# A change to a kernel

A Trainium2 kernel in Tile for eight cores. Each change is traced through the code before it is run; then its result is given, and at the end why.

## The inputs

From the reference program:

~~~python
D_MODEL = 1024
BATCH = 1
SEQ = 1024
DEPTH = 1
D_MIX = D_MODEL
D_HGRN = D_MIX // 2
D_CONV = D_MIX - D_HGRN
HGRN_HEAD_DIM = 128
HGRN_HEADS = D_HGRN // HGRN_HEAD_DIM
CHUNK = 64
CONV_WIDTH = 31
CONV_PAD = CONV_WIDTH // 2
N_IN = 5 * D_HGRN + 2 * D_CONV
PEER_HEADS = 8
PEER_KEYS = 128
PEER_EXPERTS = PEER_KEYS * PEER_KEYS
PEER_TOPK = 16
PEER_DKEY = 256
PEER_HALF = PEER_DKEY // 2
PEER_BLOCK = 128
EPS = 1e-6
kernel_name = 'hgrn2_conformer_peer_hybrid_encoder'
_drawn_inputs = setup_float32
def setup_float32(seed: int = 0) -> dict:
    key = jax.random.key(0)
    ks = jax.random.split(key, 24)
    nrm = jax.random.normal
    f32 = jnp.float32
    Dm = D_MODEL
    return {
        'x': nrm(ks[0], (BATCH, SEQ, Dm), f32),
        'c': nrm(ks[1], (BATCH, Dm), f32),
        'ada_w': nrm(ks[2], (DEPTH, Dm, 6 * Dm), f32) * (0.5 * Dm ** -0.5),
        'ada_b': nrm(ks[3], (DEPTH, 6 * Dm), f32) * 0.02,
        'norm_mix_g': 1.0 + 0.05 * nrm(ks[4], (DEPTH, Dm), f32),
        'w_in': nrm(ks[5], (DEPTH, Dm, N_IN), f32) * Dm ** -0.5,
        'lb_gamma_fwd': 0.1 * nrm(ks[6], (DEPTH + 1, D_HGRN), f32),
        'lb_gamma_bwd': 0.1 * nrm(ks[7], (DEPTH + 1, D_HGRN), f32),
        'hgrn_norm_g': 1.0 + 0.05 * nrm(ks[8], (DEPTH, D_HGRN), f32),
        'conv_w': nrm(ks[9], (DEPTH, CONV_WIDTH, D_CONV), f32) * CONV_WIDTH ** -0.5,
        'conv_b': 0.02 * nrm(ks[10], (DEPTH, D_CONV), f32),
        'conv_ln_g': 1.0 + 0.05 * nrm(ks[11], (DEPTH, D_CONV), f32),
        'conv_ln_b': 0.02 * nrm(ks[12], (DEPTH, D_CONV), f32),
        'w_out': nrm(ks[13], (DEPTH, D_MIX, Dm), f32) * D_MIX ** -0.5,
        'norm_ffn_g': 1.0 + 0.05 * nrm(ks[14], (DEPTH, Dm), f32),
        'peer_wq': nrm(ks[15], (DEPTH, Dm, PEER_HEADS * PEER_DKEY), f32) * Dm ** -0.5,
        'peer_keys1': nrm(ks[16], (DEPTH, PEER_KEYS, PEER_HALF), f32) * PEER_HALF ** -0.5,
        'peer_keys2': nrm(ks[17], (DEPTH, PEER_KEYS, PEER_HALF), f32) * PEER_HALF ** -0.5,
        'peer_u': nrm(ks[18], (DEPTH, PEER_EXPERTS, Dm), f32) * Dm ** -0.5,
        'peer_v': nrm(ks[19], (DEPTH, PEER_EXPERTS, Dm), f32),
        'final_ada_w': nrm(ks[20], (Dm, 2 * Dm), f32) * (0.5 * Dm ** -0.5),
        'final_ada_b': 0.02 * nrm(ks[21], (2 * Dm,), f32),
        'final_norm_g': 1.0 + 0.05 * nrm(ks[22], (Dm,), f32),
    }
def setup_float32(seed=0):
    import zlib
    import numpy as np
    out = dict(_drawn_inputs(seed))
    spreads = {}
    factors = {'norm_mix_g': 2.798,
     'lb_gamma_fwd': 8.0,
     'lb_gamma_bwd': 8.0,
     'hgrn_norm_g': 3.813,
     'conv_b': 16.163,
     'conv_ln_g': 11.946,
     'conv_ln_b': 29.683,
     'norm_ffn_g': 3.073}
    for name, (base, spread) in spreads.items():
        noise = np.random.default_rng([zlib.crc32(name.encode()), seed]).standard_normal(out[name].shape)
        drawn = base * np.exp(spread * noise) if base else spread * noise
        out[name] = __import__('jax').numpy.asarray(drawn.astype(out[name].dtype))
    for name, factor in factors.items():
        out[name] = (out[name] * factor).astype(out[name].dtype)
    return out
def setup_inputs():
    return {k: jnp.asarray(v).astype(jnp.bfloat16) for k, v in setup_float32(0).items()}
~~~

## The kernel

This version passes the check below. Parts that the changes do not touch are left out, as marked.

~~~python
import numpy as np
import ml_dtypes
import concourse.bass as bass
import concourse.tile as tile
from concourse import mybir
from concourse.kernels.custom_comms.mesh import tile_mesh_einops_device
F32 = mybir.dt.float32
BF = mybir.dt.bfloat16
I32 = mybir.dt.int32
ALU = mybir.AluOpType
ACT = mybir.ActivationFunctionType
AX = mybir.AxisListType
ALL = ("core_a", "core_b", "hbm")
RG = [list(range(8))]
D = 1024
EPS = 1e-6
SCALE = 120000.0
BASEQ = 512.0
def input_shard_spec():
    return {
        "peer_u": (None, ALL, None),
        "peer_v": (None, ALL, None),
        "ada_w": (None, None, ALL),
        "ada_b": (None, ALL),
        "final_ada_w": (None, ALL),
        "final_ada_b": (ALL,),
    }
def kernel(tc, ins, outs):
# ... lines 29 to 50 left out
    fin_d = nc.inline_tensor(fin_np.astype(ml_dtypes.bfloat16), "fin_c")
# ... lines 52 to 62 left out
    with es:
        persist = es.enter_context(tc.sbuf_pool(name="persist", bufs=1))
        psA = es.enter_context(tc.psum_pool(name="psA", bufs=1))
        psT = es.enter_context(tc.psum_pool(name="psT", bufs=2))
        def pa(name):
            return psA.tile([128, 512], F32, tag="a", name=name, bufs=4)
        def pt(name):
            return psT.tile([128, 1024], BF, tag="t", name=name)
        def pf2(name):
            return psA.tile([128, 2048], BF, tag="f", name=name, bufs=1)
        POOL, PE, DVE, SCA = (mybir.EngineType.Pool, mybir.EngineType.PE, mybir.EngineType.DVE, mybir.EngineType.Activation)
        ident = persist.tile([128, 128], BF, name="ident")
        flags = persist.tile([128, 4], F32, name="flags")
        cmask = persist.tile([128, 128], I32, name="cmask")
        ones = persist.tile([128, 128], BF, name="ones")
        nc.vector.memset(ones[:], 1.0)
        epsb = persist.tile([128, 1], F32, name="epsb")
        nc.vector.memset(epsb[:], EPS)
        mhalf = persist.tile([128, 8], F32, name="mhalf")
        nc.vector.memset(mhalf[:], -0.5)
        uT = persist.tile([128, 16, 8, 128], BF, name="uT")
        h2f = persist.tile([128, 1024], F32, name="h2f")
        h2r = persist.tile([128, 8, 128], F32, name="h2r")
        g2bc = persist.tile([128, 1024], BF, name="g2bc")
        hn2T = [persist.tile([128, 4, 128], BF, name=f"hn2T{a}") for a in range(2)]
        iotai = persist.tile([128, 128], I32, name="iotai")
        keysT = persist.tile([128, 2, 128], BF, name="keysT")
# ... lines 90 to 93 left out
        def rsqrt(dst, src):
            n, w = src.shape
            nc.gpsimd.tensor_scalar(dst, src, EPS, None, ALU.add)
            nc.gpsimd.tensor_tensor(dst, dst, mhalf[0:n, 0:w], ALU.pow)
        def rsqrt_dve(dst, src):
            n, w = src.shape
            v, y, u = [fp.tile([128, 8], F32, name="nt", tag=f"nt{j}")[0:n, 0:w] for j in range(3)]
            nc.vector.tensor_scalar(v, src, EPS, None, ALU.add)
            nc.vector.tensor_scalar(u.bitcast(I32), v.bitcast(I32), 1, None, ALU.logical_shift_right)
            nc.vector.tensor_scalar(y.bitcast(I32), u.bitcast(I32), -1.0, float(0x5f3759df), ALU.mult, ALU.add)
            for it in range(3):
                nc.vector.tensor_mul(u, y, y)
                nc.vector.tensor_mul(u, u, v)
                nc.vector.tensor_scalar(u, u, -0.5, 1.5, ALU.mult, ALU.add)
                nc.vector.tensor_mul(dst if it == 2 else y, y, u)
        def rsqrt_act(dst, src):
            n = src.shape[0]
            nc.scalar.activation(dst, src, ACT.Ln, bias=epsb[0:n])
            nc.scalar.activation(dst, dst, ACT.Exp, scale=-0.5)
        smask = fp.tile([128, 512], BF, name="smask")
# ... lines 114 to 116 left out
        two = fp.tile([128, 128], BF, name="two")
# ... lines 118 to 120 left out
        vecc = fp.tile([8, 128], BF, name="vecc")
        veca = fp.tile([8, 128], BF, name="veca")
        vecb = fp.tile([12, 128], BF, name="vecb")
        vec2 = fp.tile([32, 128], BF, name="vec2")
        def vload(eng, tl, row, ap, n):
            eng.dma_start(out=tl[row:row + n, :], in_=ap.rearrange("(k p) -> k p", p=128))
        perm = fp.tile([128, 128], BF, name="perm")
        nc.sync.dma_start(out=perm[:], in_=perm_d[bass.ds(dirn, 1), :, :].rearrange("a p f -> (a p) f"))
        adaw = persist.tile([128, 8, 768], BF, name="adaw", tag="w16", bufs=3)
        fadaw = fp.tile([128, 8, 256], BF, name="fadaw", tag="h3")
        xs = persist.tile([128, 8, 1024], BF, name="xs", tag="w16", bufs=3)
# ... lines 132 to 136 left out
        pay = fp.tile([128, 8], F32, name="pay")
# ... lines 138 to 142 left out
        gath = persist.tile([128, 8, 8], F32, name="gath")
# ... lines 144 to 149 left out
        cw = fp.tile([124, 128], BF, name="cw")
# ... lines 151 to 155 left out
        kuT = fp.tile([128, 16, 128], BF, name="kuT")
        nc.gpsimd.memset(kuT[:], 0.0)
        sT = fp.tile([128, 8, 128], BF, name="sT", tag="r1")
# ... lines 159 to 161 left out
        def warm(n, rhs):
            wt = pa("warm")
            for _ in range(n):
                nc.tensor.matmul(wt[:], lhsT=ones[:], rhs=rhs, start=True, stop=True)
        colc = fp.tile([128, 8], F32, name="colc")
        tp = pf2("tpv")
        nc.tensor.transpose(tp[:, 0:8], vecc[:], ident[0:8, 0:8])
        nc.vector.tensor_copy(colc[:], tp[:, 0:8])
        csig = fp.tile([128, 8], F32, name="csig")
        nc.scalar.activation(csig[:], colc[:], ACT.Sigmoid)
        cact = fp.tile([128, 8], BF, name="cact")
        nc.vector.tensor_mul(cact[:], csig[:], colc[:])
        cola = fp.tile([128, 8], F32, name="cola")
        ps = pa("mv")
# ... lines 176 to 183 left out
        tp = pf2("tpa")
# ... lines 185 to 191 left out
        modC = persist.tile([128, 64], F32, name="modC")
        xT = persist.tile([128, 8, 8, 128], BF, name="xT", tag="w16", bufs=3)
        junk = fp.tile([128, 1024], BF, name="junk", tag="e4")
        junk2 = fp.tile([128, 1024], BF, name="junk2", tag="r5")
        ssx = [fp.tile([128, 2], F32, name=f"ssx{j}") for j in range(4)]
        rsx = [fp.tile([128, 2], F32, name=f"rsx{j}") for j in range(4)]
        def square(i):
            acc = ssx[i // 2][:, i % 2:i % 2 + 1]
            if i in (2, 3):
                nc.vector.tensor_tensor_reduce(junk2[:], xs[:, i, :], xs[:, i, :], 1.0 / D, 0.0, ALU.mult, ALU.add, acc)
            else:
                nc.scalar.activation(junk[:], xs[:, i, :], ACT.Square, scale=1.0 / 32, accum_out=acc)
        def xscale(i):
            for b in range(2):
                nc.vector.tensor_scalar(xs[:, i + b, :], xs[:, i + b, :], rsx[i // 2][:, b:b + 1], None, ALU.mult)
        def xtr(i):
            tp = pt("tpx")
            for k in range(8):
                nc.tensor.transpose(tp[:, k * 128:(k + 1) * 128], xs[:, i, k * 128:(k + 1) * 128], perm[:])
            return tp
        def xevac(i, tp, eng):
            eng(xT[:, i, :, :], tp[:].rearrange("p (k t) -> p k t", k=8))
        dgs = []
        for j in range(2):
            dg = persist.tile([128, 2, 31, 128], BF, name=f"dgm{j}", tag="w16", bufs=3)
            dgs.append(dg)
        def build_dg(m, a, b):
            W, n = slice(a, b), b - a
            nc.gpsimd.affine_select(out=dgs[m // 2][:, m % 2, W, :],
                                    in_=cwv[:, m, W].unsqueeze(2).broadcast_to([128, n, 128]),
                                    pattern=[[0, n], [-1, 128]], compare_op=ALU.is_equal, fill=0.0, base=0,
                                    channel_multiplier=1)
        square(0)
        wh = fp.tile([128, 3, 8, 128], BF, name="wh", tag="wh")
        xo = fp.tile([128, 1024], BF, name="xo")
        xh = fp.tile([32, 1024], BF, name="xh", tag="e3")
# ... lines 228 to 239 left out
        keys = fp.tile([128, 2, 128], BF, name="keys")
# ... lines 241 to 247 left out
        cwT = fp.tile([128, 124], BF, name="cwT")
        tp = pf2("tpc")
        nc.tensor.transpose(tp[:, 0:124], cw[:], ident[0:124, 0:124])
        warm(4, smask[:])
        col = fp.tile([128, 12], F32, name="col")
# ... lines 253 to 265 left out
        A1 = fp.tile([128, 8], F32, name="A1")
        nc.vector.scalar_tensor_tensor(A1[:], modC[:, 8:16], 1.0, col[:, 0:8], ALU.add, ALU.mult)
        wgc = persist.tile([128, 8, 1536], BF, name="wgc", tag="wgc")
# ... lines 269 to 274 left out
        un0 = persist.tile([128, 4, 1024], BF, name="un0", tag="ws")
# ... lines 276 to 278 left out
        B1b = fp.tile([128, 8], BF, name="B1b")
# ... lines 280 to 288 left out
        lbd = fp.tile([128, 4], F32, name="lbd")
        lb = fp.tile([128, 1], F32, name="lb")
        omlb = fp.tile([128, 1], F32, name="omlb")
        nomlb = fp.tile([128, 1], F32, name="nomlb")
# ... lines 293 to 303 left out
        wz = fp.tile([128, 8, 128], BF, name="wz", tag="bba")
        wqs = fp.tile([128, 8, 128], BF, name="wqs", tag="bbb")
# ... lines 306 to 310 left out
        def zproj(hf):
            ps = pzs[hf] = pa("pz")
            for k in range(8):
                nc.tensor.matmul(ps[:], lhsT=wz[:, k, :], rhs=xT[:, hf * 4:hf * 4 + 4, k, :], start=(k == 0), stop=(k == 7))
# ... lines 315 to 320 left out
        wv = fp.tile([128, 8, 128], BF, name="wv", tag="c1")
        bz = fp.tile([128, 4], F32, name="bz")
        ps = pa("pb1")
# ... lines 324 to 328 left out
        sso = fp.tile([128, 4], F32, name="sso")
        nc.gpsimd.memset(sso[:], 1.0)
        hoT = fp.tile([128, 8, 160], BF, name="hoT")
        ab = fp.tile([128, 2, 8, 2], F32, name="ab")
# ... lines 333 to 337 left out
        HS = [slice(0, 512), slice(512, 1024)]
        g1bc = fp.tile([128, 1024], BF, name="g1bc")
        g1d = fp.tile([128, 8, 128], BF, name="g1d", tag="abc")
        g1p = []
        def spread(hf):
            ps = pa("pbc")
            for kk in range(4):
                nc.tensor.matmul(ps[:, kk * 128:(kk + 1) * 128], lhsT=ones[:], rhs=g1d[:, hf * 4 + kk, :], start=True, stop=True)
            g1p.append(ps)
        def sso_squares():
            nc.scalar.activation(junk[:], xo[:], ACT.Square, scale=1.0 / 32, accum_out=sso[:, 0:1])
            nc.scalar.activation(junk[0:32, :], xh[:], ACT.Square, scale=1.0 / 32, accum_out=sso[0:32, 1:2])
            rsqrt(sso[:, 2:4], sso[:, 0:2])
        sg = fp.tile([128, 1024], F32, name="sg", tag="h1")
        qz = fp.tile([128, 1024], F32, name="qz", tag="h3")
        kf = fp.tile([128, 1024], BF, name="kf", tag="r5")
        logf = fp.tile([128, 1024], F32, name="logf", tag="h2")
        for hf in range(2):
# ... lines 356 to 366 left out
        for hf in range(2):
# ... lines 368 to 371 left out
        bvt = fp.tile([128, 128], BF, name="bvt")
        ps = pa("pb2")
# ... lines 374 to 378 left out
        xnm = fp.tile([128, 1024], BF, name="xnm", tag="bba")
        xnh = fp.tile([32, 1024], BF, name="xnh", tag="r2")
        nc.vector.tensor_scalar(xnm[:], xo[:], sso[:, 2:3], None, ALU.mult)
        nc.vector.tensor_scalar(xnh[:], xh[:], sso[0:32, 3:4], None, ALU.mult)
        vv = fp.tile([128, 8, 128], BF, name="vv", tag="r4")
        def values(hf):
            ps = pa("pv")
            for i in range(4):
                o = ps[:, i * 128:(i + 1) * 128]
                for k in range(8):
                    nc.tensor.matmul(o, lhsT=xT[:, hf * 4 + i, k, :], rhs=wv[:, k, :], start=(k == 0), stop=False)
                nc.tensor.matmul(o, lhsT=two[:], rhs=bvt[:], start=False, stop=True)
            return ps
        def vcopy(hf, ps):
            nc.scalar.copy(vv[:, hf * 4:(hf + 1) * 4, :], ps[:].rearrange("p (i t) -> p i t", i=4))
        bb = fp.tile([128, 1024], F32, name="bb", tag="bb2")
        def scan_b(hf):
            nc.vector.tensor_tensor_scan(bb[:, HS[hf]], smask[:], logf[:, HS[hf]], 0.0, ALU.mult, ALU.add)
        def queries_mm(hf):
            ps = pa("pq")
            for k in range(8):
                nc.tensor.matmul(ps[:], lhsT=wqs[:, k, :], rhs=xT[:, hf * 4:hf * 4 + 4, k, :], start=(k == 0), stop=(k == 7))
            return ps
        qh = fp.tile([128, 1024], F32, name="qh")
        def queries_act(hf, ps):
            nc.scalar.activation(qz[:, HS[hf]], ps[:], ACT.Tanh, scale=0.5, bias=bz[:, 2:3])
            nc.scalar.activation(qh[:, HS[hf]], ps[:], ACT.Identity, scale=0.5, bias=bz[:, 2:3])
        def queries_mul(hf):
            nc.vector.scalar_tensor_tensor(qf[:, HS[hf]], qz[:, HS[hf]], 1.0, qh[:, HS[hf]], ALU.add, ALU.mult)
        abc = fp.tile([128, 128, 8], F32, name="abc", tag="abc")
        zz = fp.tile([128, 3, 16, 64], BF, name="zz", tag="wh")
        b3 = bb[:].rearrange("p (n c) -> p n c", c=64)
        bm = fp.tile([128, 16, 64], F32, name="bm", tag="h2")
        bl = fp.tile([128, 16, 64], F32, name="bl", tag="h1")
        e1 = fp.tile([128, 1024], BF, name="e1", tag="e1")
        e2 = fp.tile([128, 1024], BF, name="e2", tag="e2")
        e3 = fp.tile([128, 1024], BF, name="e3", tag="e3")
        e4 = fp.tile([128, 1024], BF, name="e4", tag="e4")
# ... lines 417 to 419 left out
        an = [fp.tile([128, 8], F32, name=f"an{j}") for j in range(2)]
# ... lines 421 to 424 left out
        def mk_bl(hf, eng):
            eng.tensor_tensor(bl[:, N8[hf], :], b3[:, N8[hf], 63:64].broadcast_to([128, 8, 64]), b3[:, N8[hf], :], ALU.subtract)
        def mk_bm(hf, eng):
            eng.tensor_tensor(bm[:, N8[hf], :], b3[:, N8[hf], :], b3[:, N8[hf], 31:32].broadcast_to([128, 8, 64]), ALU.subtract)
        def exp_state(hf):
            nc.scalar.activation(e4[:, HS[hf]], blf[:, HS[hf]], ACT.Exp)
            nc.scalar.activation(an[hf][:], b3[:, N8[hf], 63], ACT.Exp)
        def exp_1(hf):
            nc.scalar.activation(e1[:, HS[hf]], bmf[:, HS[hf]], ACT.Exp)
        def exp_2(hf):
            nc.scalar.activation(e2[:, HS[hf]], bmf[:, HS[hf]], ACT.Exp, scale=-1.0)
        def exp_3(hf):
            nc.scalar.activation(e3[:, HS[hf]], bb[:, HS[hf]], ACT.Exp)
        def mk_ku(hf):
            nc.vector.tensor_mul(ku[:, HS[hf]], kf[:, HS[hf]], e4[:, HS[hf]])
        def tr_ku(hf):
            tp = pt("tku")
            for i in range(4):
                nc.tensor.transpose(tp[:, i * 128:(i + 1) * 128], ku[:, hf * 512 + i * 128:hf * 512 + (i + 1) * 128], ident[:])
            return tp
        def cp_ku(hf, tp):
            for par in range(2):
                P = slice(64 * par, 64 * par + 64)
                nc.scalar.copy(kuT[P, hf * 8 + par:hf * 8 + 8:2, :], tp[P, 0:512].rearrange("p (i t) -> p i t", i=4))
        def mk_abc(hf):
            nc.gpsimd.tensor_copy(abc[:, :, 1:8], an[hf][:, 1:8].unsqueeze(1).broadcast_to([128, 128, 7]))
        def updates(hf):
            pu = psA.tile([128, 128, 8], F32, name="pu", tag="f", bufs=1)
            for j in range(8):
                n = hf * 8 + j
                for b in range(2):
                    V = slice(64 * b, 64 * b + 64)
                    nc.tensor.matmul(pu[:, V, j], lhsT=kuT[:, n, :], rhs=vv[:, n // 2, V], start=True, stop=True)
            return pu
        def scan_s(hf, pu):
            if hf == 1:
                nc.vector.scalar_tensor_tensor(pu[:, :, 0], Sb0[:].rearrange("p (d n) -> p d n", n=8)[:, :, 7], an[1][:, 0:1],
                                               pu[:, :, 0], ALU.mult, ALU.add)
            nc.vector.tensor_tensor_scan((Sb0, Sb1)[hf][:], abc[:].rearrange("p d n -> p (d n)"),
                                         pu[:].rearrange("p d n -> p (d n)"), 0.0, ALU.mult, ALU.add)
        def mk_rel(hf):
            H, N = HS[hf], N8[hf]
            nc.vector.tensor_mul(qr[:, H], qf[:, H], e1[:, H])
            nc.vector.tensor_mul(zz[:, 0, N, 0:32], kf3[:, N, 0:32], e23[:, N, 0:32])
            nc.vector.tensor_mul(zz[:, 1, N, 32:64], kf3[:, N, 32:64], e23[:, N, 32:64])
            nc.vector.tensor_copy(zz[:, 2, N, 32:64], qr3[:, N, 32:64])
        def mk_qe(hf):
            nc.vector.tensor_mul(qe[:, HS[hf]], qf[:, HS[hf]], e3[:, HS[hf]])
        def scores_mm(hf):
            ps = pa("psc")
            for i in range(4):
                t = hf * 4 + i
                kr1, kr2, qr2 = [zz[:, j, 2 * t:2 * t + 2, :].rearrange("p n c -> p (n c)") for j in range(3)]
                nc.tensor.matmul(ps[:, i * 128:(i + 1) * 128], lhsT=kr1,
                                 rhs=qr[:, t * 128:(t + 1) * 128], start=True, stop=False)
                nc.tensor.matmul(ps[:, i * 128:(i + 1) * 128], lhsT=kr2, rhs=qr2, start=False, stop=True)
            return ps
        def scores_mask(hf, ps):
            nc.vector.copy_predicated(sT[:, hf * 4:(hf + 1) * 4, :], cmask[:].unsqueeze(1).broadcast_to([128, 4, 128]), ps[:].rearrange("p (i t) -> p i t", i=4))
        def outputs(hf, eng):
            ps = pa("po")
            for i in range(4):
                t = hf * 4 + i
                nc.tensor.matmul(ps[:, i * 128:(i + 1) * 128], lhsT=vv[:, t, :], rhs=sT[:, t, :], start=True, stop=False)
                for j in range(0 if t else 1, 2):
                    n = 2 * t + j
                    nc.tensor.matmul(ps[:, i * 128 + j * 64:i * 128 + (j + 1) * 64], lhsT=SbS[(n - 1) // 8][:, :, (n - 1) % 8],
                                     rhs=qe[:, n * 64:(n + 1) * 64], start=False, stop=(j == 1))
            for i in range(4):
                t = hf * 4 + i
                eng(osend[:, bass.ds(dirn * (7 - 2 * t) + t, 1), :].rearrange("p a t -> p (a t)"), ps[:, i * 128:(i + 1) * 128])
        sgate = fp.tile([128, 4, 128], F32, name="sgate", tag="qh")
        gs = fp.tile([128, 4, 128], F32, name="gs", tag="c1")
        hc = [fp.tile([128, 160], BF, name=f"hc{m}") for m in range(4)]
        cy = fp.tile([128, 4, 128], F32, name="cy", tag="bb2")
        cyb = fp.tile([128, 4, 128], BF, name="cyb")
        def gate_mm(ps, ms):
            for m in ms:
                for k in range(8):
                    nc.tensor.matmul(ps[:, m * 128:(m + 1) * 128], lhsT=wg[:, k, m * 128:(m + 1) * 128],
                                     rhs=hoT[:, k, 16:144], start=(k == 0), stop=(k == 7))
        def gate_act(ps):
            nc.scalar.activation(gs[:], ps[:].rearrange("p (m t) -> p m t", m=4), ACT.Tanh, scale=0.5)
        def gate_mul(ps):
            nc.vector.scalar_tensor_tensor(sgate[:], gs[:], 1.0, ps[:].rearrange("p (m t) -> p m t", m=4), ALU.add, ALU.mult)
        def conv_in_mm(m):
            pz = pa("pca")
            for k in range(8):
                nc.tensor.matmul(pz[:, 160:320], lhsT=wc[:, k, 512 + m * 128:512 + (m + 1) * 128],
                                 rhs=hoT[:, k, :], start=(k == 0), stop=(k == 7))
            for k in range(8):
                nc.tensor.matmul(pz[:, 0:160], lhsT=wc[:, k, m * 128:(m + 1) * 128],
                                 rhs=hoT[:, k, :], start=(k == 0), stop=(k == 7))
            return pz
        def conv_in_mul(m, pz):
            csg = fp2.tile([128, 160], F32, name="csg")
            nc.scalar.activation(csg[:], pz[:, 160:320], ACT.Tanh, scale=0.5)
            nc.vector.scalar_tensor_tensor(hc[m][:], csg[:], 1.0, pz[:, 0:160], ALU.add, ALU.mult)
        def conv(m):
            pc = pa("pcv")
            for w in range(31):
                nc.tensor.matmul(pc[:, 0:128], lhsT=dgs[m // 2][:, m % 2, w, :], rhs=hc[m][:, w + 1:w + 129],
                                 start=(w == 0), stop=(w == 30))
            nc.scalar.activation(cyb[:, m, :], pc[:, 0:128], ACT.Identity, bias=col2[:, 20 + m:21 + m])
            nc.scalar.activation(cy[:, m, :], pc[:, 0:128], ACT.Identity, bias=col2[:, 20 + m:21 + m])
# ... lines 530 to 537 left out
        nc.scalar.preload_act_table_set("exp_and_others")
        tpo = pt("tpo")
        for k in range(8):
            nc.tensor.transpose(tpo[:, k * 128:(k + 1) * 128], xnm[:, k * 128:(k + 1) * 128], ident[:])
        tph = pf2("tph")
        for k in range(8):
            nc.tensor.transpose(tph[:, k * 32:(k + 1) * 32], xnh[:, k * 128:(k + 1) * 128], ident[0:32, 0:32])
        pq0 = queries_mm(0)
        tp0 = tr_ku(0)
# ... lines 547 to 561 left out
        Sb0 = fp.tile([128, 1024], BF, name="Sb0", tag="r3")
        Sb1 = fp.tile([128, 1024], BF, name="Sb1", tag="h3")
        SbS = [s_[:].rearrange("p (d n) -> p d n", n=8) for s_ in (Sb0, Sb1)]
        hal = fp.tile([128, 8, 32], F32, name="hal")
        hal4 = hal[:].rearrange("p k (a b) -> p k a b", b=16)
        abb = [ab[:, j].unsqueeze(3).broadcast_to([128, 8, 2, 16]) for j in range(2)]
        nc.vector.tensor_tensor(hal4, tph[:, 0:256].rearrange("p (k a b) -> p k a b", k=8, b=16), abb[0], ALU.mult)
        nc.vector.tensor_tensor(hoT[:].rearrange("p k (a b) -> p k a b", b=16)[:, :, 0::9, :], hal4, abb[1], ALU.add)
        for k in range(8):
            nc.vector.tensor_scalar(hoT[:, k, 16:144], tpo[:, k * 128:(k + 1) * 128], A1[:, k:k + 1], B1[:, k:k + 1], ALU.mult, ALU.add)
        qf = fp.tile([128, 1024], BF, name="qf", tag="r2")
        queries_mul(0)
# ... lines 574 to 600 left out
        osend = fp.tile([128, 8, 128], BF, name="osend", tag="r5")
        outputs(0, nc.scalar.copy)
        pz1 = conv_in_mm(1)
        conv_in_mul(1, pz1)
        pg = pa("pg")
        gate_mm(pg, range(4))
        gate_act(pg)
# ... lines 608 to 612 left out
        wo = persist.tile([128, 8, 1024], BF, name="wo", tag="w16", bufs=3)
        for a in range(2):
            nc.sync.dma_start(out=wo[:, a * 4:(a + 1) * 4, :], in_=w_out[a * 512:(a + 1) * 512, :].rearrange("(k p) c -> p k c", p=128))
        orecv = fp.tile([128, 8, 128], BF, name="orecv", tag="r2")
        tile_mesh_einops_device(tc, orecv[:], osend[:], rearrange="R p S t -> S p R t", replica_groups=RG)
        build_dg(3, 16, 31)
        nc.gpsimd.iota(iotai[:], [[1, 128]], base=0, channel_multiplier=0)
        def u_transpose(c, act):
            un = un0[:, c, :] if c < 4 else un1[:, c - 4, :]
            tp = pt("tu")
            for k in range(8):
                nc.tensor.transpose(tp[:, k * 128:(k + 1) * 128], un[:, k * 128:(k + 1) * 128], ident[:])
            eng = nc.scalar.copy if act else nc.vector.tensor_copy
            eng(uT[:, c, :, :], tp[:].rearrange("p (k t) -> p k t", k=8))
        col2 = fp.tile([128, 32], F32, name="col2")
        tp = pt("tpc")
        nc.tensor.transpose(tp[:, 0:32], vec2[:], ident[0:32, 0:32])
        conv_in_mul(2, pz2)
        gate_mul(pg)
# ... lines 632 to 634 left out
        fng = persist.tile([128, 8], F32, name="fng")
        nc.vector.tensor_copy(fng[:], col2[:, 8:16])
        hng = fp.tile([128, 4], F32, name="hng")
        nc.vector.tensor_scalar(hng[:], col2[:, 16:20], 0.5, None, ALU.mult)
        hgb = fp.tile([128, 8], F32, name="hgb")
        nc.vector.tensor_scalar(hgb[:], col2[:, 24:32], 0.5, None, ALU.mult)
        A2 = fp.tile([128, 8], F32, name="A2")
        nc.vector.scalar_tensor_tensor(A2[:], modC[:, 32:40], 1.0, col2[:, 0:8], ALU.add, ALU.mult)
        pz3 = conv_in_mm(3)
        conv_in_mul(3, pz3)
# ... lines 645 to 647 left out
        of = fp.tile([128, 4, 128], F32, name="of", tag="h1")
        osq = fp.tile([128, 4, 128], BF, name="osq", tag="r1")
        oT = fp.tile([128, 8, 128], BF, name="oT", tag="e1")
        ol = fp.tile([128, 512], F32, name="ol", tag="h2")
        for m in range(4):
            nc.vector.tensor_add(of[:, m, :], orecv[:, m, :], orecv[:, 4 + m, ::-1])
        wqt = [persist.tile([128, 8, 1024], BF, name=f"wq{j}", tag="w16", bufs=3) for j in range(2)]
        un1 = persist.tile([128, 12, 1024], BF, name="un1", tag="wgc")
        def load_wq(j):
            nc.vector.tensor_copy(wqt[j][0:1, 0, 0:1], of[0:1, 0, 0:1])
            nc.sync.dma_start(out=wqt[j][:], in_=wq[:, j * 1024:(j + 1) * 1024].rearrange("(k p) c -> p k c", p=128))
        def load_un1(b):
            nc.sync.dma_start(out=un1[:, 6 * b:6 * b + 6, :],
                              in_=ins["peer_u"][0][512 + 768 * b:1280 + 768 * b, :].rearrange("(c p) d -> p c d", p=128))
        nc.vector.tensor_copy(un1[0:1, 0, 0:1], of[0:1, 0, 0:1])
# ... lines 663 to 665 left out
        conv(1)
        pon = pa("pon")
        nc.tensor.matmul(pon[:], lhsT=ones[:], rhs=osq[:].rearrange("p m t -> p (m t)"), start=True, stop=True)
        nc.scalar.preload_act_table_set("natural_log_exp_and_others")
        rsqrt_act(ol[:], pon[:])
# ... lines 671 to 676 left out
        for j in range(2):
            tp = pt("tpk")
            nc.tensor.transpose(tp[:, 0:128], keys[:, j, :], ident[:])
            nc.vector.tensor_copy(keysT[:, j, :], tp[:, 0:128])
        conv(3)
        load_wq(1)
        load_un1(1)
        pm = pa("pmu")
        for m in range(4):
            nc.tensor.matmul(pm[:, 0:128], lhsT=ones[:], rhs=cyb[:, m, :], start=(m == 0), stop=(m == 3))
        pmix = [pa("pmix0"), pa("pmix1")]
        for hf in range(2):
            nc.tensor.matmul(pmix[hf][:], lhsT=ident[:], rhs=xo[:, HS[hf]], start=True, stop=False)
        cd = fp.tile([128, 4, 128], F32, name="cd", tag="r3")
        nc.vector.scalar_tensor_tensor(cd[:], pm[:, 0:128].unsqueeze(1).broadcast_to([128, 4, 128]), -1.0 / 512, cy[:],
                                       ALU.mult, ALU.add)
        csq = fp.tile([128, 4, 128], BF, name="csq", tag="r5")
        nc.scalar.activation(csq[:], cd[:], ACT.Square, scale=512.0 ** -0.5)
        u_transpose(0, 0)
        pv2 = pa("pvar")
        for m in range(4):
            nc.tensor.matmul(pv2[:, 0:128], lhsT=ones[:], rhs=csq[:, m, :], start=(m == 0), stop=(m == 3))
        crs = fp.tile([128, 128], F32, name="crs")
        rsqrt_act(crs[:], pv2[:, 0:128])
        nc.scalar.preload_act_table_set("exp_and_others")
        for hf in range(2):
# ... lines 703 to 705 left out
        cs = fp.tile([128, 4, 128], F32, name="cs", tag="e2")
        for m in range(4):
            nc.scalar.activation(cs[:, m, :], cd[:, m, :], ACT.Tanh, scale=hgb[:, m:m + 1], bias=hgb[:, 4 + m:5 + m])
        cl = fp.tile([128, 4, 128], F32, name="cl", tag="c1")
        for m in range(4):
            nc.vector.tensor_scalar(cl[:, m, :], cd[:, m, :], hgb[:, m:m + 1], hgb[:, 4 + m:5 + m], ALU.mult, ALU.add)
        for a in range(2):
            M = slice(2 * a, 2 * a + 2)
            nc.vector.scalar_tensor_tensor(oT[:, 4 + 2 * a:6 + 2 * a, :], cs[:, M, :], 1.0, cl[:, M, :], ALU.add, ALU.mult)
        nc.scalar.preload_act_table_set("natural_log_exp_and_others")
        for c in (1, 2):
            u_transpose(c, 0)
        ss2 = fp.tile([128, 4], F32, name="ss2")
        junk = fp.tile([128, 1024], BF, name="junk", tag="r2")
        for hf in range(2):
            for k in (4, 5):
                nc.tensor.matmul(pmix[hf][:], lhsT=oT[:, k, :], rhs=wo[:, k, HS[hf]], start=False, stop=False)
        for hf in range(2):
            for k in (6, 7):
                nc.tensor.matmul(pmix[hf][:], lhsT=oT[:, k, :], rhs=wo[:, k, HS[hf]], start=False, stop=(k == 7))
            nc.scalar.activation(junk[:, HS[hf]], pmix[hf][:], ACT.Square, scale=1.0 / 32, accum_out=ss2[:, hf:hf + 1])
        nc.vector.tensor_scalar(ss2[:, 2:3], ss2[:, 0:1], EPS, None, ALU.add)
        for c in (3, 4):
            u_transpose(c, 0)
        nc.scalar.activation(ss2[:, 3:4], ss2[:, 1:2], ACT.Ln, bias=ss2[:, 2:3])
        nc.scalar.activation(ss2[:, 3:4], ss2[:, 3:4], ACT.Exp, scale=-0.5)
        hnb = [fp.tile([128, 512], BF, name=f"hnb{j}", tag=f"e{3 + j}") for j in range(2)]
        nc.vector.tensor_scalar(hnb[0][:], pmix[0][:], ss2[:, 3:4], None, ALU.mult)
        nc.scalar.activation(hnb[1][:], pmix[1][:], ACT.Copy, scale=ss2[:, 3:4])
        th2 = [pt("th2a"), pt("th2b")]
        for k in range(8):
            nc.tensor.transpose(th2[k // 4][:, k % 4 * 128:(k % 4 + 1) * 128], hnb[k // 4][:, k % 4 * 128:(k % 4 + 1) * 128], ident[:])
        for k in range(4):
            nc.vector.tensor_scalar(hn2T[0][:, k, :], th2[0][:, k * 128:(k + 1) * 128], A2[:, k:k + 1], modC[:, 24 + k:25 + k], ALU.mult, ALU.add)
            nc.scalar.activation(hn2T[1][:, k, :], th2[1][:, k * 128:(k + 1) * 128], ACT.Identity, scale=A2[:, 4 + k:5 + k],
                                 bias=modC[:, 28 + k:29 + k])
        for hf in range(2):
            nc.vector.tensor_copy(h2f[:, HS[hf]], pmix[hf][:])
        for q in range(8):
            nc.sync.dma_start(out=h2r[:, q, :], in_=h2f[q * 16:(q + 1) * 16, :].rearrange("a (j c) -> a j c", j=8))
        for c in range(5, 10):
            u_transpose(c, 1)
        f0.__exit__(None, None, None)
        hall = persist.tile([128, 2, 8, 4, 128], BF, name="hall", tag="w16", bufs=3)
        for hf in range(2):
            tile_mesh_einops_device(tc, hall[:, hf], hn2T[hf][:], repeat="R p k t -> S p R k t", replica_groups=RG)
        qa = tc.manual_schedule(engines={PE, SCA})
        qa.__enter__()
        skey = persist.tile([128, 16, 128], F32, name="skey", tag="ws")
        def queries(m4):
            ps = pa("pqy")
            for j in range(4):
                m = m4 * 4 + j
                for k in range(8):
                    nc.tensor.matmul(ps[:, j * 128:(j + 1) * 128], lhsT=wqt[m // 8][:, k, (m % 8) * 128:(m % 8 + 1) * 128],
                                     rhs=hn2T[k // 4][:, k % 4, :], start=(k == 0), stop=(k == 7))
            qTb = fp2.tile([128, 512], BF, name="qTb")
            nc.scalar.copy(qTb[:], ps[:])
            return qTb
        def key_scores(m4, qTb):
            ps2 = pa("psy")
            for j in range(4):
                m = m4 * 4 + j
                nc.tensor.matmul(ps2[:, j * 128:(j + 1) * 128], lhsT=qTb[:, j * 128:(j + 1) * 128],
                                 rhs=keysT[:, m % 2, :], start=True, stop=True)
            nc.vector.scalar_tensor_tensor(
                skey[:, m4 * 4:(m4 + 1) * 4, :].bitcast(I32), ps2[:].rearrange("p (j n) -> p j n", j=4).bitcast(I32),
                -128, iotai[:].unsqueeze(1).broadcast_to([128, 4, 128]), ALU.bitwise_and, ALU.bitwise_or)
# ... lines 774 to 780 left out
        for a in range(2):
            vt = persist.tile([128, 8, 1024], BF, name=f"vt{a}", tag="w16", bufs=3)
            nc.gpsimd.tensor_copy(vt[0:1, 0, 0:1], hall[0:1, 1, 0, 0, 0:1])
            nc.sync.dma_start(out=vt[:], in_=ins["peer_v"][0][a * 1024:(a + 1) * 1024, :].rearrange("(c p) d -> p c d", p=128))
            vts.append(vt)
        front.close()
        pp = es.enter_context(tc.sbuf_pool(name="peer", bufs=1, reuse_waits="tile"))
        pp2 = es.enter_context(tc.sbuf_pool(name="peer2", bufs=2, reuse_waits="tile"))
        Ag = pp.tile([128, 16, 8, 8, 16], BF, name="Ag")
        tops = pp.tile([128, 16, 16], F32, name="tops")
        for m in range(16):
            tmp = pp2.tile([128, 128], F32, name="tmp")
            nc.vector.max(tops[:, m, 0:8], skey[:, m, :])
            nc.vector.match_replace(tmp[:], tops[:, m, 0:8], skey[:, m, :], -3e38)
            nc.vector.max(tops[:, m, 8:16], tmp[:])
        t4 = tops[:].rearrange("p (h s) j -> p h s j", s=2)
        rng = pp.tile([128, 16], F32, name="rng")
        nc.vector.tensor_sub(rng[:], tops[:, :, 0], tops[:, :, 15])
        r2 = rng[:].rearrange("p (h s) -> p h s", s=2)
        rs = pp.tile([128, 8], F32, name="rs")
        nc.vector.tensor_add(rs[:], r2[:, :, 0], r2[:, :, 1])
        nc.vector.tensor_scalar(rs[:], rs[:], 1e-30, 1.0 / SCALE, ALU.max, ALU.mult)
        ri = pp.tile([128, 8], F32, name="ri")
        nc.vector.reciprocal(ri[:], rs[:])
        ids = pp.tile([128, 16, 16], I32, name="ids")
        nc.vector.tensor_scalar(ids[:], tops[:].bitcast(I32), 127, None, ALU.bitwise_and)
        dif = pp.tile([128, 16, 16], F32, name="dif")
        nc.vector.tensor_tensor(dif[:], tops[:], tops[:, :, 15:16].broadcast_to([128, 16, 16]), ALU.subtract)
        qi = pp.tile([128, 16, 16], I32, name="qi")
        nc.vector.tensor_tensor(dif[:].rearrange("p (h s) j -> p h (s j)", s=2),
                                dif[:].rearrange("p (h s) j -> p h (s j)", s=2),
                                ri[:].unsqueeze(2).broadcast_to([128, 8, 32]), ALU.mult)
        nc.vector.tensor_scalar(qi[:], dif[:], BASEQ / 2, None, ALU.add)
        pk = pp.tile([128, 16, 16], I32, name="pk")
        nc.vector.tensor_scalar(qi[:], qi[:], 14, None, ALU.logical_shift_left)
# ... lines 816 to 818 left out
        fin = pp.tile([128, 8, 16], F32, name="fin")
        for h in range(8):
            cand = pp2.tile([128, 16, 16], I32, name="cand", tag="oa")
            nc.gpsimd.tensor_tensor(cand[:], pk[:, 2 * h, :].unsqueeze(2).broadcast_to([128, 16, 16]),
                                    pk[:, 2 * h + 1, :].unsqueeze(1).broadcast_to([128, 16, 16]), ALU.add)
            cf = cand[:].rearrange("p a b -> p (a b)").bitcast(F32)
            nc.vector.max(fin[:, h, 0:8], cf)
            tmp2 = pp2.tile([128, 256], F32, name="tmp2", tag="ob")
# ... lines 827 to 829 left out
        sl1 = pp.tile([128, 8, 16], I32, name="sl1", tag="dif")
        sl2 = pp.tile([128, 8, 16], I32, name="sl2", tag="qi")
        slq = pp.tile([128, 8, 16], I32, name="slq", tag="pk")
# ... lines 833 to 835 left out
        sc = pp.tile([128, 8, 16], F32, name="sc")
        nc.vector.tensor_tensor(sc[:], slq[:], slq[:, :, 0:1].broadcast_to([128, 8, 16]), ALU.subtract)
        nc.vector.tensor_tensor(sc[:], sc[:], rs[:].unsqueeze(2).broadcast_to([128, 8, 16]), ALU.mult)
        slT = pp.tile([128, 3, 128], BF, name="slT")
        ex = pp.tile([128, 8, 16], F32, name="ex")
        def routing_end():
            zs = pp.tile([128, 8], F32, name="zs")
            nc.vector.reduce_sum(zs[:], ex[:], axis=AX.X)
            zr = pp.tile([128, 8], F32, name="zr")
            nc.vector.reciprocal(zr[:], zs[:])
            slots = pp.tile([128, 3, 8, 16], BF, name="slots")
            nc.vector.tensor_tensor(slots[:, 2, :, :], ex[:], zr[:].unsqueeze(2).broadcast_to([128, 8, 16]), ALU.mult)
            nc.vector.tensor_copy(slots[:, 0, :, :], sl1[:])
            nc.vector.tensor_copy(slots[:, 1, :, :], sl2[:])
            tp = pt("tsl")
            for j in range(3):
                nc.tensor.transpose(tp[:, j * 128:(j + 1) * 128], slots[:, j, :, :].rearrange("p h j -> p (h j)"), ident[:])
            nc.vector.tensor_copy(slT[:], tp[:, 0:384].rearrange("p (j t) -> p j t", j=3))
        irep = pp.tile([128, 128, 16], BF, name="irep")
        nc.gpsimd.iota(irep[:], [[1, 128], [0, 16]], base=0, channel_multiplier=0, allow_small_or_imprecise_dtypes=True)
        wrs = []
        wrall = persist.tile([128, 3, 8, 16, 32], BF, name="wrall", tag="wgc")
        wsends = []
        def w_build(step):
            ch, sub = divmod(step, 2)
            if sub == 0:
                wsends.append((pp if ch % 2 == 0 else persist).tile([128, 8, 16, 32], BF, name="wsend", tag="ws"))
            wsend = wsends[ch]
            tt0 = ch * 32 + sub * 16
            def bc16(j):
                return slT[:, j, tt0:tt0 + 16].unsqueeze(1).broadcast_to([128, 128, 16])
            oa = pp2.tile([128, 128, 16], BF, name="oa")
            ob = pp2.tile([128, 128, 16], BF, name="ob")
            nc.vector.tensor_tensor(ob[:], irep[:], bc16(1), ALU.is_equal)
            nc.vector.tensor_tensor(oa[:], irep[:], bc16(0), ALU.is_equal)
            nc.vector.tensor_tensor(oa[:], oa[:], bc16(2), ALU.mult)
            for t4i in range(4):
                ps = pa("pw")
                for j in range(4):
                    t = t4i * 4 + j
                    nc.tensor.matmul(ps[:, j * 128:(j + 1) * 128], lhsT=ob[:, :, t], rhs=oa[:, :, t], start=True, stop=True)
                t0 = sub * 16 + t4i * 4
                nc.scalar.copy(wsend[:, :, :, t0:t0 + 4].rearrange("p S c t -> p (S c) t"),
                               ps[:].rearrange("p (t e) -> p e t", t=4))
            if sub == 1:
                wr = wrall[:, ch] if ch < 3 else pp.tile([128, 8, 16, 32], BF, name="wr3", tag="ws")[:]
                tile_mesh_einops_device(tc, wr, wsend[:], rearrange="R p S c t -> S p R c t", replica_groups=RG)
                wrs.append(wr)
        def spread_all(dst, src):
            dg = pp2.tile([128, 8, 128], BF, name="dg8", tag="oa")
            nc.vector.tensor_tensor(dg[:], ident[:].unsqueeze(1).broadcast_to([128, 8, 128]),
                                    src.unsqueeze(2).broadcast_to([128, 8, 128]), ALU.mult)
            for hf in range(2):
                ps = pa("pbc")
                for kk in range(4):
                    nc.tensor.matmul(ps[:, kk * 128:(kk + 1) * 128], lhsT=ones[:], rhs=dg[:, hf * 4 + kk, :], start=True, stop=True)
                nc.scalar.copy(dst[:, hf * 512:(hf + 1) * 512], ps[:])
        gfc = pp.tile([128, 8], F32, name="gfc")
        nc.vector.scalar_tensor_tensor(gfc[:], modC[:, 56:64], 1.0, fng[:], ALU.add, ALU.mult)
        for hf in range(2):
            for c in range(16):
                if hf == 0 and c < 6:
                    u_transpose(c + 10, 1)
                ps = pa("pact")
                for k in range(8):
                    nc.tensor.matmul(ps[:], lhsT=uT[:, c, k, :],
                                     rhs=hall[:, k // 4, hf * 4:(hf + 1) * 4, k % 4, :], start=(k == 0), stop=(k == 7))
                nc.scalar.activation(Ag[:, c, :, hf * 4:(hf + 1) * 4, :],
                                     ps[:].rearrange("p (R q t) -> p q R t", R=4, q=8), ACT.Gelu)
                if hf == 0 and c == 10:
                    nc.scalar.activation(ex[:], sc[:], ACT.Exp)
                if hf == 0 and c == 12:
                    routing_end()
                if hf == 0 and c == 13:
                    spread_all(g2bc, modC[:, 40:48])
                step = 16 * hf + c - 15
                if 0 <= step < 16 and step % 2 == 0:
                    w_build(step // 2)
        qa.__exit__(None, None, None)
        ym = tc.manual_schedule(engines={PE, SCA, DVE})
        ym.__enter__()
        finc = persist.tile([128, 2, 128], BF, name="finc")
        nc.sync.dma_start(out=finc[:], in_=fin_d[:, :, :])
        G2 = pp2.tile([128, 128], F32, name="G2", tag="tmp")
        gfs = pp.tile([128, 2, 128], BF, name="gfs")
        ssl = [pp.tile([128, 2], F32, name=f"ssl{q}") for q in range(8)]
        zts = [pp.tile([128, 128], F32, name=f"zt{q}") for q in range(8)]
        ys = [pp.tile([128, 128], BF, name=f"ys{q}") for q in range(8)]
        oalls = persist.tile([128, 8, 8, 128], BF, name="oalls", tag="w16", bufs=3)
        outq = out[0].rearrange("(r t) d -> r (t d)", r=8)
        def last_gains():
            nc.vector.tensor_copy(G2[:], finc[:, 0, :])
            g8 = pp.tile([128, 2, 8], BF, name="g8")
            nc.vector.tensor_copy(g8[:, 0, :], gfc[:])
            nc.vector.tensor_copy(g8[:, 1, :], modC[:, 48:56])
            g8T = pp.tile([8, 2, 128], BF, name="g8T")
            for j in range(2):
                tp = pt("tg8")
                nc.tensor.transpose(tp[0:8, 0:128], g8[:, j, :], ident[:])
                nc.vector.tensor_copy(g8T[:, j, :], tp[0:8, 0:128])
            ps = pa("pgf")
            for j in range(2):
                nc.tensor.matmul(ps[:, j * 128:(j + 1) * 128], lhsT=finc[0:8, 1, :], rhs=g8T[:, j, :], start=True, stop=True)
            nc.vector.tensor_copy(gfs[:], ps[:, 0:256].rearrange("p (j c) -> p j c", j=2))
        def weigh(q):
            wr = wrs[q // 2].rearrange("p R c t -> p c R t")[:, :, :, q % 2 * 16:q % 2 * 16 + 16]
            nc.vector.tensor_tensor(Ag[:, :, q, :, :], Ag[:, :, q, :, :], wr, ALU.mult)
        def expert_sum(q, between):
            ysend = pp2.tile([128, 1024], BF, name="ysend", tag="oa")
            for hf in range(2):
                if hf == 1:
                    between()
                ps = pa("py")
                for c in range(16):
                    nc.tensor.matmul(ps[:], lhsT=Ag[:, c, q, :, :].rearrange("p R t -> p (R t)"),
                                     rhs=vts[c // 8][:, c % 8, HS[hf]], start=(c == 0), stop=(c == 15))
                nc.vector.tensor_mul(ysend[:, HS[hf]], ps[:], g2bc[:, HS[hf]])
            tile_mesh_einops_device(tc, ys[q][:], ysend[:], reduce="R (S a) (j c) -> S (a j) c", op=ALU.add,
                                    sizes={"j": 8}, replica_groups=RG)
        def residual(q):
            nc.vector.tensor_add(zts[q][:], ys[q][:], h2r[:, q, :])
            zj = pp2.tile([128, 128], BF, name="zj")
            nc.scalar.activation(zj[:], zts[q][:], ACT.Square, scale=1.0 / 32, accum_out=ssl[q][:, 0:1])
        def norm(q):
            pn = psA.tile([128, 2, 512], F32, tag="f", name="pn", bufs=1)
            nc.tensor.matmul(pn[:, 0, 0:1], lhsT=G2[:], rhs=ssl[q][:, 0:1], start=True, stop=True)
            rsqrt_act(ssl[q][:, 1:2], pn[:, 0, 0:1])
            zl = pp2.tile([128, 128], F32, name="zl")
            zo = pp2.tile([128, 128], BF, name="zo")
            nc.vector.scalar_tensor_tensor(zl[:], zts[q][:], ssl[q][:, 1:2], gfs[:, 0, :], ALU.mult, ALU.mult)
            nc.vector.tensor_add(zo[:], zl[:], gfs[:, 1, :])
            oall = oalls[:, q]
            tile_mesh_einops_device(tc, oall, zo[:], repeat="R p d -> S p R d", replica_groups=RG)
            nc.sync.dma_start(out=outq[:, q * 16 * D:(q + 1) * 16 * D].rearrange("r (p c) -> p r c", p=128), in_=oall)
        weigh(0)
        nc.scalar.preload_act_table_set("natural_log_exp_and_others")
        for q in range(8):
            if q < 7:
                weigh(q + 1)
            def between(q=q):
                if q == 0:
                    last_gains()
                else:
                    norm(q - 1)
            if q:
                residual(q - 1)
            expert_sum(q, between)
        residual(7)
        norm(7)
        ym.__exit__(None, None, None)
~~~

## The check

Each version is built for the chip and then run in the instruction-level simulator with its race detector on. The run must end, and the outputs must be finite and agree with the reference within bounds. A version can fail by a data race, a semaphore race, a deadlock, NaN or inf, wrong values, a read of memory that it has not written, or a refusal by the build. The simulator fills memory that was never written with NaN and refuses most reads of bytes that still belong to an earlier tile. Tile gives a tile its slot at its first write; tiles of one tag take their slots in the order in which the code first writes them, while other ready work may be reordered; a deadlock over slots is found when the kernel is built. The race detector takes semaphore waits and drains, with what follows from them, as order. Queue order serves between TensorE's matmuls and transposes, except in the row-tile case below; on another engine it does not order a compute instruction's write after an earlier compute instruction's read, whatever the distance. It also counts as data races, when nothing orders them, two engines on one PSUM bank and 32-partition quadrant, reads included; two matmuls from different row tiles of one tiling mode into one bank and quadrant; and two Pool instructions in which different Q7 cores both read or both write the same 16 partitions, the cores being counted from each operand's start partition. A wait on an engine's compute instruction covers its earlier compute instructions. Most reads of SBUF or PSUM bytes last written under another tensor's name are refused, padding included.

## Change 1, to the kernel above

~~~diff
--- before.py
+++ after.py
@@ -892,6 +892,30 @@
                 nc.scalar.copy(dst[:, hf * 512:(hf + 1) * 512], ps[:])
         gfc = pp.tile([128, 8], F32, name="gfc")
         nc.vector.scalar_tensor_tensor(gfc[:], modC[:, 56:64], 1.0, fng[:], ALU.add, ALU.mult)
+        finc = persist.tile([128, 2, 128], BF, name="finc")
+        nc.sync.dma_start(out=finc[:], in_=fin_d[:, :, :])
+        G2 = pp2.tile([128, 128], F32, name="G2", tag="tmp")
+        gfs = pp.tile([128, 2, 128], BF, name="gfs")
+        ssl = [pp.tile([128, 2], F32, name=f"ssl{q}") for q in range(8)]
+        zts = [pp.tile([128, 128], F32, name=f"zt{q}") for q in range(8)]
+        ysum = pp.tile([128, 128], F32, name="ysum")
+        def last_gains():
+            nc.vector.tensor_copy(G2[:], finc[:, 0, :])
+            g8 = pp.tile([128, 2, 8], BF, name="g8")
+            nc.vector.tensor_copy(g8[:, 0, :], gfc[:])
+            nc.vector.tensor_copy(g8[:, 1, :], modC[:, 48:56])
+            g8T = pp.tile([8, 2, 128], BF, name="g8T")
+            for j in range(2):
+                tp = pt("tg8")
+                nc.tensor.transpose(tp[0:8, 0:128], g8[:, j, :], ident[:])
+                nc.vector.tensor_copy(g8T[:, j, :], tp[0:8, 0:128])
+            ps = pa("pgf")
+            for j in range(2):
+                nc.tensor.matmul(ps[:, j * 128:(j + 1) * 128], lhsT=finc[0:8, 1, :], rhs=g8T[:, j, :], start=True, stop=True)
+            nc.vector.tensor_copy(gfs[:], ps[:, 0:256].rearrange("p (j c) -> p j c", j=2))
+        def weigh(q):
+            wr = wrs[q // 2].rearrange("p R c t -> p c R t")[:, :, :, q % 2 * 16:q % 2 * 16 + 16]
+            nc.vector.tensor_tensor(Ag[:, :, q, :, :], Ag[:, :, q, :, :], wr, ALU.mult)
         for hf in range(2):
             for c in range(16):
                 if hf == 0 and c < 6:
@@ -911,36 +935,16 @@
                 step = 16 * hf + c - 15
                 if 0 <= step < 16 and step % 2 == 0:
                     w_build(step // 2)
+                if hf == 1 and c == 12:
+                    weigh(0)
+                if hf == 1 and c == 13:
+                    last_gains()
         qa.__exit__(None, None, None)
         ym = tc.manual_schedule(engines={PE, SCA, DVE})
         ym.__enter__()
-        finc = persist.tile([128, 2, 128], BF, name="finc")
-        nc.sync.dma_start(out=finc[:], in_=fin_d[:, :, :])
-        G2 = pp2.tile([128, 128], F32, name="G2", tag="tmp")
-        gfs = pp.tile([128, 2, 128], BF, name="gfs")
-        ssl = [pp.tile([128, 2], F32, name=f"ssl{q}") for q in range(8)]
-        zts = [pp.tile([128, 128], F32, name=f"zt{q}") for q in range(8)]
-        ys = [pp.tile([128, 128], BF, name=f"ys{q}") for q in range(8)]
         oalls = persist.tile([128, 8, 8, 128], BF, name="oalls", tag="w16", bufs=3)
         outq = out[0].rearrange("(r t) d -> r (t d)", r=8)
-        def last_gains():
-            nc.vector.tensor_copy(G2[:], finc[:, 0, :])
-            g8 = pp.tile([128, 2, 8], BF, name="g8")
-            nc.vector.tensor_copy(g8[:, 0, :], gfc[:])
-            nc.vector.tensor_copy(g8[:, 1, :], modC[:, 48:56])
-            g8T = pp.tile([8, 2, 128], BF, name="g8T")
-            for j in range(2):
-                tp = pt("tg8")
-                nc.tensor.transpose(tp[0:8, 0:128], g8[:, j, :], ident[:])
-                nc.vector.tensor_copy(g8T[:, j, :], tp[0:8, 0:128])
-            ps = pa("pgf")
-            for j in range(2):
-                nc.tensor.matmul(ps[:, j * 128:(j + 1) * 128], lhsT=finc[0:8, 1, :], rhs=g8T[:, j, :], start=True, stop=True)
-            nc.vector.tensor_copy(gfs[:], ps[:, 0:256].rearrange("p (j c) -> p j c", j=2))
-        def weigh(q):
-            wr = wrs[q // 2].rearrange("p R c t -> p c R t")[:, :, :, q % 2 * 16:q % 2 * 16 + 16]
-            nc.vector.tensor_tensor(Ag[:, :, q, :, :], Ag[:, :, q, :, :], wr, ALU.mult)
-        def expert_sum(q, between):
+        def expert_sum(q, between, yr):
             ysend = pp2.tile([128, 1024], BF, name="ysend", tag="oa")
             for hf in range(2):
                 if hf == 1:
@@ -949,11 +953,15 @@
                 for c in range(16):
                     nc.tensor.matmul(ps[:], lhsT=Ag[:, c, q, :, :].rearrange("p R t -> p (R t)"),
                                      rhs=vts[c // 8][:, c % 8, HS[hf]], start=(c == 0), stop=(c == 15))
+                if hf == 0 and q:
+                    residual(q - 1, yr)
                 nc.vector.tensor_mul(ysend[:, HS[hf]], ps[:], g2bc[:, HS[hf]])
-            tile_mesh_einops_device(tc, ys[q][:], ysend[:], reduce="R (S a) (j c) -> S (a j) c", op=ALU.add,
-                                    sizes={"j": 8}, replica_groups=RG)
-        def residual(q):
-            nc.vector.tensor_add(zts[q][:], ys[q][:], h2r[:, q, :])
+            yrecv = pp2.tile([128, 8, 128], BF, name="yrecv", tag="ob")
+            tile_mesh_einops_device(tc, yrecv[:], ysend[:], rearrange="R (S a) (j c) -> S (a j) R c", sizes={"j": 8}, replica_groups=RG)
+            return yrecv
+        def residual(q, yrecv):
+            nc.vector.reduce_sum(ysum[:], yrecv[:].rearrange("p R c -> p c R"), axis=AX.X)
+            nc.vector.tensor_add(zts[q][:], ysum[:], h2r[:, q, :])
             zj = pp2.tile([128, 128], BF, name="zj")
             nc.scalar.activation(zj[:], zts[q][:], ACT.Square, scale=1.0 / 32, accum_out=ssl[q][:, 0:1])
         def norm(q):
@@ -967,19 +975,15 @@
             oall = oalls[:, q]
             tile_mesh_einops_device(tc, oall, zo[:], repeat="R p d -> S p R d", replica_groups=RG)
             nc.sync.dma_start(out=outq[:, q * 16 * D:(q + 1) * 16 * D].rearrange("r (p c) -> p r c", p=128), in_=oall)
-        weigh(0)
         nc.scalar.preload_act_table_set("natural_log_exp_and_others")
+        yr = None
         for q in range(8):
             if q < 7:
                 weigh(q + 1)
             def between(q=q):
-                if q == 0:
-                    last_gains()
-                else:
+                if q:
                     norm(q - 1)
-            if q:
-                residual(q - 1)
-            expert_sum(q, between)
-        residual(7)
+            yr = expert_sum(q, between, yr)
+        residual(7, yr)
         norm(7)
         ym.__exit__(None, None, None)
~~~

### Trace

1. The hunks, in order.
 - Hunk 1 moves `finc`, `G2` (tag `tmp`), `gfs`, `ssl`, `zts`, `last_gains` and `weigh` above the expert activation loop, and adds `ysum` (128x128 F32, 512 bytes per partition).
 - Hunk 2 calls `weigh(0)` at hf == 1, c == 12 and `last_gains()` at hf == 1, c == 13, both inside the loop. It drops the old definitions and the eight `ys` tiles (8 x 256 = 2048 bytes per partition), and gives `expert_sum` an argument `yr`.
 - Hunk 3 calls `residual(q - 1, yr)` inside `expert_sum`, after the hf 0 matmuls. The reducing exchange becomes a rearranging one into `yrecv` (tag `ob`). `residual` gains a `reduce_sum` into `ysum`.
 - Hunk 4 removes the `weigh(0)` that stood after the loop, and changes the driver loop to carry `yr`.

2. Hunk 1, `finc` and `G2`. `finc` is written by `nc.sync.dma_start(out=finc[:], in_=fin_d[:, :, :])` before `last_gains` in the code, and Tile orders its readers behind that DMA. `G2` takes its slot at `nc.vector.tensor_copy(G2[:], finc[:, 0, :])`. Tag `tmp` has two buffers of 512 bytes. The sixteen `tmp` tiles are all first written earlier, and none is read after its own `nc.vector.max(tops[:, m, 8:16], tmp[:])`, so a slot is free. This closes.

3. Hunk 1, the other operands of `last_gains`. `gfc` is written by the line just above the moved block. `modC` is a persistent tile that `spread_all(g2bc, modC[:, 40:48])` already reads inside the loop. The final-norm columns 56:64 feed `gfc` before the loop. Columns 48:56 have their writers in left-out lines, but the old place read the same columns of the same tile with no printed write between. `ps` is tag `a`, `tp` is tag `t`; each is evacuated by a Vector copy at once. The Vector copies read one PSUM input each, which the Trainium skill's PSUM page permits.

4. Does the moved `last_gains` jam the TensorE order under `qa`? At hf 1, c 13 the step is 16 + 13 - 15 = 14, so `w_build(7)` is issued first, then the two transposes and two matmuls. They need Vector copies of `gfc`, `modC` and `finc`, none of which needs a later TensorE instruction. Tag `a` has four buffers, and the older holders are released by Scalar evacuations issued before. No cycle appears.

5. Hunk 2, the index ranges of `weigh(0)`. It executes `nc.vector.tensor_tensor(Ag[:, :, q, :, :], Ag[:, :, q, :, :], wr, ALU.mult)` with q = 0. `Ag` is `[128, 16, 8, 8, 16]`, that is partition, c, q, R, t. The read covers all sixteen c and all eight R of block 0.

6. Who writes those elements? The only writer before it is `nc.scalar.activation(Ag[:, c, :, hf * 4:(hf + 1) * 4, :], ...)`, one c and four R per trip.
 - Trip hf 0, c 0 writes c 0, all q, R 0 to 3.
 - Trip hf 0, c 15 completes R 0 to 3 for every c.
 - Trip hf 1, c 0 writes R 4 to 7 of c 0.
 - Trip hf 1, c 12 writes R 4 to 7 of c 12, and then the new `weigh(0)` follows.
 - Trips hf 1, c 13, 14 and 15 write R 4 to 7 of those c afterwards.
 So at the time of `weigh(0)`, `Ag[:, 13:16, 0, 4:8, :]` has no writer. That is 3 x 4 x 16 = 192 elements per partition.

7. Could the dependency tracking put `weigh(0)` after the three later activations? Vector is outside the `qa` engine list and may move among ready work. However, Tile traces accesses in the order of the code: `weigh(0)` comes first and both reads and writes `Ag[:, 13, 0, 4:8, :]`, so the activation of c 13 is the later access and is made to wait for it. The order is fixed as read before write.

8. Could a whole earlier write of `Ag` cover it? Printed lines give none: `Ag = pp.tile(...)` is followed by no memset, and left-out lines 816 to 818, 827 to 829 and 833 to 835 sit among the top-k steps around `pk`, `fin` and `sl1`. No printed line there or after names `Ag` as an output except the activation. A finding stands: `weigh(0)` reads bytes never written under the name `Ag`.

9. What do the bytes hold? Pool `peer` is opened after `front.close()`, so its tiles are likely to lie on bytes released from the front pools. Such bytes were last written under another tensor's name, and the simulator refuses that read. If some had never been written, the fill is NaN and the read is still of unwritten memory.

10. A second consequence. Even with harmless bytes, the activations of hf 1, c 13 to 15 then overwrite `Ag[:, 13:16, 0, 4:8, :]` with unweighted Gelu values. Hunk 4 removed the later `weigh(0)`, so `expert_sum(0)` would sum unweighted experts. That would be wrong values, met only after the read of step 6.

11. The `wr` operand of `weigh(0)`. `wrs[0]` is appended in `w_build(1)`, at step 2, hf 1, c 1, so the list entry exists at c 12, and `wrall[:, 0]` is delivered by the exchange that Tile tracks. Closed by `wrs.append(wr)`.

12. Hunk 3, `yrecv`. Tag `ob` holds slots as large as 128 x 16 BF elements, 4096 bytes; `yrecv` needs 8 x 128 x 2 = 2048. Two buffers: at q = 2, the slot of q = 0 is needed, and its reader `residual(0, yr)` was issued in `expert_sum(1)`. At q = 7 the slot of q = 5 was read in `expert_sum(6)`. No cycle: the exchange of q needs `ysend` of q and that earlier reader, both earlier in the code.

13. Hunk 3, the order in Vector's queue. In `expert_sum(1)`, `residual(0, yr)` waits for the exchange of q 0, whose source was finished by Vector in `expert_sum(0)`. The PSUM tile `ps` is only held meanwhile. `norm(0)` comes in `between()` at hf 1, after the Square writes `ssl[0][:, 0:1]`. The final pair `residual(7, yr)` and `norm(7)` keeps that order.

14. Hunk 3, `reduce_sum`. Input is the view `p c R`, reduced over R of size 8, output `ysum` F32 of 128 columns, so no low-precision accumulation arises. `ysum` has one buffer; the next write follows the previous `tensor_add` on the same engine, with Tile supplying the wait. At q = 0 the `None` argument is unused because of `if hf == 0 and q`. Space falls by about 1.5 KiB in `pp`, so no sum is needed.

15. Weighing. The exchange change and the moved `last_gains` hold up. The fault is the early `weigh(0)`: three c blocks of R 4 to 7 are read before the activations that produce them, on every schedule. The read itself precedes any spread of NaN and any comparison of values, so the forecast is a refused read of memory not written under that name, with NaN as the alternative report and wrong values behind it.

Verdict before the run: it reads memory that it has not written, or goes out of bounds (chance of passing: 2 in 100).

### Result

The version read memory that it had not written, or went out of bounds.

~~~text
concourse.bass_interp.WorkerFailure: Worker process crashed during simulation: 1 (exit code 1), 2 (exit code 1), 3 (exit code 1), 4 (exit code 1), 5 (exit code 1), 6 (exit code 1), 7 (exit code 1), 8 (exit code 1)
Worker 1 raised RuntimeError: Attempt to read data for sbuf tensor Ag_1581 (id: 144) accessed memory that's potentially conflicting with
- nomlb_403 (line 292, id: 66)
- wqs_437 (line 305, id: 68)
- xnm_574 (line 379, id: 81)
- e3_587 (line 415, 
~~~

## Trying a fix

Steps 6 to 9 found it: `Ag_1581` (id 144), read by `weigh(0)` at c == 12, lies over `nomlb_403` (line 292, id 66), `wqs_437`, `xnm_574` and `e3_587`; there the message is cut. `weigh(0)` has to follow the c == 15 activation, the last writer.

~~~diff
--- before.py
+++ after.py
@@ -936,5 +936,5 @@
                 if 0 <= step < 16 and step % 2 == 0:
                     w_build(step // 2)
-                if hf == 1 and c == 12:
+                if hf == 1 and c == 15:
                     weigh(0)
                 if hf == 1 and c == 13:
~~~

After the activation of hf 1, c 15, all 16 c and 8 R of block 0 are written, so `weigh(0)` reads only `Ag`'s own bytes and no later activation overwrites its product. No tile or byte is added. Still unproven by a run are the moved `last_gains`, `yrecv` in tag `ob`, filled by pushes, and `residual` inside `expert_sum`; all look closed in slots and order, so a pass is likely. Chance of passing: 90 in 100.

The patched version passed the check.

The pass confirms that `weigh(0)` placed after the c 15 activation reads only written elements of `Ag`. The exchange into `yrecv`, the moved `last_gains` and `residual` inside `expert_sum` passed with it, none of them tested alone. The patch cures the fault, though the patched version was not run on a chip. It takes back the early place of `weigh(0)` and keeps the rest of the change. The line could equally stand after the loop, before `qa.__exit__`.

## Why change 1 failed

Tile keeps a read and a write of the same elements of one tile in the order of the code, so a consumer placed before a producer reads first on every schedule. The old kernel was protected by `weigh(0)` standing after the loop. By the code, a chip would be harmed too: stale bytes are multiplied, then overwritten with unweighted Gelu values, which `expert_sum(0)` sums. Not run.

The trace in hindsight. The forecast was right, by the right cause. Steps 5 to 7 decided it: the read range of `weigh(0)`, the activation's write range per trip, and the tracked order; the 192 elements recount correctly. One detail of step 4 is false: the TensorE instructions of `last_gains` need no Vector copy of `finc`. The matmuls read `finc[0:8, 1, :]` as the DMA loaded it, and the Vector copy of `finc` is `G2`, which `norm` uses. Its conclusion, that no cycle appears, is not changed by this. A sentence of step 8 is false too: the activation is not the only printed line that names `Ag` as an output, since `weigh` multiplies `Ag` in place. It reads the same elements that it writes, so it cannot be the earlier writer that step 8 looked for, and the finding stands.

Step 8 rested partly on left-out lines for the absence of another writer, and step 9 called the released front bytes only likely. The message bears out both, naming front tiles under `Ag`. Step 3 left the writers of `modC` columns 48:56 to left-out lines. The patched version keeps the moved `last_gains` and the `yrecv` exchange, so the closings of steps 2 to 4 and 12 to 14 agree with its pass. The second consequence, step 10, is absent there: `weigh(0)` follows the last activation, so no Gelu value is written over its product.

To carry over. When a consumer is moved into the loop that produces its tile, list the index ranges written up to the consumer's place in the code, over all trips so far, and compare them with the consumer's whole range. Check which axis the outer loop splits, since every element consumed must have its writer before the consumer in the order of the code.
